# A change to a kernel

A Trainium2 kernel in raw Bass. Each change is traced through the code before it is run; then its result is given, and at the end why.

## The inputs

From the reference program:

~~~python
D_MODEL = 1024
BATCH = 1
SEQ = 1024
DEPTH = 1
DEC_BATCH = 8
DEC_SEQ = 4
PAST_LEN = 512
PAGE_SIZE = 128
MIX_WIDTH = D_MODEL
GDN_WIDTH = MIX_WIDTH // 2
GDN_HEADS = 4
GDN_DK = GDN_WIDTH // GDN_HEADS
GDN_DV = GDN_WIDTH // GDN_HEADS
GDN_CONV = 4
GDN_CHUNK = 64
DIFF_WIDTH = MIX_WIDTH - GDN_WIDTH
DIFF_HEADS = 4
DIFF_DV = DIFF_WIDTH // DIFF_HEADS
DIFF_DQK = DIFF_DV // 2
Q_BLOCK = 128
D_FF = 2816
FFN_CONV = 3
EPS = 1e-6
COL_GDN_Z = 3 * GDN_WIDTH
COL_GDN_B = 4 * GDN_WIDTH
COL_GDN_A = COL_GDN_B + GDN_HEADS
COL_DIFF = COL_GDN_A + GDN_HEADS
IN_COLS = COL_DIFF + 3 * DIFF_WIDTH
kernel_name = 'hybrid_gdn_diffattn_step'
~~~

The reference program's inputs, by name, type and shape:

~~~text
x_prompt: float32 [1, 1024, 1024]
x_sample: float32 [8, 4, 1024]
state_gdn_conv: float32 [1, 8, 3, 1536]
state_gdn_S: float32 [1, 8, 4, 128, 128]
cache_k: float32 [1, 40, 128, 4, 128]
cache_v: float32 [1, 40, 128, 4, 128]
page_table: int32 [8, 4]
state_ffn_conv: float32 [1, 8, 2, 5632]
attn_norm_g: float32 [1, 1024]
w_in: float32 [1, 1024, 3592]
gdn_conv_w: float32 [1, 4, 1536]
gdn_A_log: float32 [1, 4]
gdn_dt_bias: float32 [1, 4]
gdn_out_norm_g: float32 [1, 128]
diff_q_norm_g: float32 [1, 64]
diff_k_norm_g: float32 [1, 64]
diff_lambda_q1: float32 [1, 64]
diff_lambda_k1: float32 [1, 64]
diff_lambda_q2: float32 [1, 64]
diff_lambda_k2: float32 [1, 64]
diff_subln_g: float32 [1, 128]
w_out: float32 [1, 1024, 1024]
ffn_norm_g: float32 [1, 1024]
w_up: float32 [1, 1024, 5632]
ffn_conv_w: float32 [1, 3, 5632]
ffn_conv_b: float32 [1, 5632]
w_down: float32 [1, 2816, 1024]
~~~

## The kernel

This version passes the check below. Parts that the changes do not touch are left out, as marked.

~~~python
import math
from contextlib import ExitStack
import concourse.bass as bass
from concourse import mybir
F32 = mybir.dt.float32
F32R = mybir.dt.float32r
BF16 = mybir.dt.bfloat16
I32 = mybir.dt.int32
ALU = mybir.AluOpType
ACT = mybir.ActivationFunctionType
AX = mybir.AxisListType
P = 128
D = 1024
KT = D // P
SEQ = 1024
NB = 8
NL = 4
NS = NB * NL
T = SEQ + NS
# ... lines 20 to 23 left out
HALF = 64
# ... lines 25 to 38 left out
NT = SEQ // P
# ... lines 40 to 51 left out
def r32(ap):
    return ap.bitcast(F32)
# ... lines 54 to 61 left out
        at = (self.top + 31) // 32 * 32
# ... lines 63 to 73 left out
def hybrid_step(nc, i, o):
    held = []
    def sem(name):
        held.append(nc.alloc_semaphore(name=name))
        return held[-1]
# ... lines 79 to 91 left out
        "ident": keep.sb("ident", [P, P]),
# ... lines 93 to 114 left out
    o_hi = o_split.at("o_hi", [P, KT, T], F32R, o_at)
    o_lo = o_split.at("o_lo", [P, KT, T], F32R, o_at + 4 * KT * T)
# ... lines 117 to 141 left out
def norm_and_projection(nc, i, o, c, feat, ba, x_hi, x_lo, x_scratch, z_scratch, z_out, sem):
# ... lines 143 to 199 left out
    ba_loaded, ba_split, ba_projected, ba_kept, ba_turned, ba_put = (
        sem(f"ba_{x}") for x in ("loaded", "split", "projected", "kept", "turned", "put"))
# ... lines 202 to 249 left out
    def bank(kind, x):
# ... lines 251 to 272 left out
    with nc.Block() as block:
        @block.sync
        def _(sp):
# ... lines 276 to 333 left out
        def _(pool):
            pool.sem_inc(state_put, CREDIT)
            pool.sem_inc(tail_kept, CREDIT)
            pool.memset(c["ident"][:, :], 0.0).then_inc(consts_zero, 1)
# ... lines 338 to 364 left out
            def square(j):
                t, g, _, _ = job(j)
# ... lines 367 to 387 left out
                nc.gpsimd.tensor_tensor(lo[:, :], sq[j % 2][:, :], r32(hi[:, :]), ALU.subtract).then_inc(sq_lo_made, 1)
# ... lines 389 to 391 left out
        def _(act):
# ... lines 393 to 412 left out
            def x_high(t):
                n = rows_of(t)
                act.wait_ge(valued, t + 1)
                nc.scalar.copy(x_hi[:, :, tokens(t)], value[t % 2][:, :, 0:n]).then_inc(x_hi_done, 1)
            def high(n, s):
                act.wait_ge(loaded[s], high_loaded(n, s))
                act.wait_ge(projected, done(n - 2))
                nc.scalar.activation(w_hi[s][:, :, :], raw[s][:, :, :], ACT.Copy).then_inc(split_hi, 1)
# ... lines 421 to 466 left out
            def keep_ba(g):
# ... lines 468 to 470 left out
                nc.scalar.copy(ba_T[:, g * TG:(g + 1) * TG], small[0:4 * H, g % 2, 0:TG]).then_inc(ba_kept, 1)
            def square_root(j):
                _, _, _, e = job(j)
# ... lines 474 to 478 left out
            def keep_rows(p):
# ... lines 480 to 483 left out
                nc.scalar.copy(tok[p % NTOK][0:n, :], small[0:n, bank("rows", p), :]).then_inc(tok_kept, 1)
# ... lines 485 to 493 left out
            for n in range(K0, NTILE):
# ... lines 495 to 501 left out
                if n < V0 or Q0 <= n < Z0:
# ... lines 503 to 507 left out
                    nc.scalar.copy(feat[:, t, :].rearrange("p (g t) -> p g t", g=NG), psum[s][:, :, 0:TG]).then_inc(evacuated, 1)
                elif n < Q0:
# ... lines 510 to 512 left out
                    nc.scalar.copy(buf[:, n - V0, 0:T].rearrange("p (g t) -> p g t", g=NG), psum[s][:, :, 0:TG]).then_inc(evacuated, 1)
                else:
# ... lines 515 to 518 left out
                    nc.scalar.copy(acc[s][:, 0:T].rearrange("p (g t) -> p g t", g=NG), psum[s][:, :, 0:TG]).then_inc(evacuated, 1)
                    act.wait_ge(evacuated, done(n))
                    nc.scalar.dma_start(z_scratch[:, n - Z0, :], acc[s][:, 0:T]).then_inc(z_out[s], 16)
# ... lines 522 to 531 left out
        def _(dve):
# ... lines 533 to 535 left out
            def low(n, s):
                dve.wait_ge(split_hi, done(n))
                nc.vector.tensor_tensor(w_lo[s][:, :, :], raw[s][:, :, :], r32(w_hi[s][:, :, :]),
                                        ALU.subtract).then_inc(split_lo, 1)
# ... lines 540 to 553 left out
            def keep_raw(t):
                n = rows_of(t)
                for half in range(2):
                    dve.wait_ge(raw_turned, 2 * t + half + 1)
                    nc.vector.tensor_copy(xT[:, half * 4:half * 4 + 4, tokens(t)],
                                          raw_bank(t, half).rearrange("p (k t) -> p k t", k=4)[:, :, 0:n]).then_inc(raw_kept, 1)
# ... lines 560 to 580 left out
            nc.vector.tensor_tensor(ba_w[:, :, 2 * H:4 * H], ba_raw[:, :, :], r32(ba_w[:, :, 0:2 * H]), ALU.subtract).then_inc(ba_split, 1)
# ... lines 582 to 602 left out
            def keep_gates():
                turned = small[:, 1, 0:(NT + 1) * 4 * H].rearrange("p (t x c) -> p t x c", x=2, c=2 * H)
                dve.wait_ge(ba_turned, 1)
                nc.vector.tensor_copy(ba[:, 0:NT, :], turned[:, 0:NT, 0, :]).then_inc(ba_put, 1)
                nc.vector.tensor_copy(ba[0:NS, NT, :], turned[0:NS, NT, 0, :]).then_inc(ba_put, 1)
                dve.wait_ge(ba_put, 2)
                nc.vector.tensor_tensor(ba[:, 0:NT, :], turned[:, 0:NT, 1, :], ba[:, 0:NT, :], ALU.add).then_inc(ba_put, 1)
                nc.vector.tensor_tensor(ba[0:NS, NT, :], turned[0:NS, NT, 1, :], ba[0:NS, NT, :], ALU.add).then_inc(ba_put, 1)
# ... lines 611 to 633 left out
            def head_scale(j):
                t, g, gain, _ = job(j)
# ... lines 636 to 641 left out
            for n in range(K0, NTILE):
                if n + 2 < NTILE:
                    low(n + 2, n % 2)
                if n == K0:
# ... lines 646 to 648 left out
                    for x in range(2):
                        half = slice(x * HALF, (x + 1) * HALF)
                        nc.vector.tensor_copy(halves_r[half, half], c["ones"][half, half]).then_inc(ones_put, 1)
# ... lines 652 to 663 left out
        def _(pe):
            pe.sem_inc(projected, CREDIT)
            def raw_turn(t):
                n = rows_of(t)
                pe.wait_ge(x_loaded[t], 16)
                for half in range(2):
                    if t >= 2:
                        pe.wait_ge(raw_kept, 2 * t + half - 3)
# ... lines 672 to 691 left out
            nc.tensor.transpose(psum[0][:, 0, 0:20], rows[:, :], c["ident"][0:20, 0:20]).then_inc(rows_turned, 1)
# ... lines 693 to 702 left out
            for j in range(3 * H):
                half, at = j // (3 * H // 2), j % (3 * H // 2)
# ... lines 705 to 756 left out
            def sum_squares(j):
                _, _, _, e = job(j)
# ... lines 759 to 765 left out
                nc.tensor.matmul(small[:, bank("job", j), 0:TG], summed[:, :], lo[:, :], start=False, stop=True).then_inc(sq_summed, 1)
# ... lines 767 to 820 left out
def level_masks(pool, mask, levels, n, made, turned=False, first=0):
# ... lines 822 to 843 left out
def delta_and_attention(nc, i, o, c, feat, ba, key_in, at_scratch, dd_scratch, z_out, S_out, sem):
# ... lines 845 to 881 left out
    turned, block_kept, multiplied, out_kept = (sem(f"a_{n}") for n in ("block_turned", "block_kept", "multiplied", "out_kept"))
    beg_ready, qg_ready = sem("c_beg_ready"), sem("c_qg_ready")
    cut = sem("c_cut")
# ... lines 885 to 896 left out
    NC = NT
# ... lines 898 to 903 left out
    for _, qb in units:
# ... lines 905 to 935 left out
    def cols(h, b, at=0):
# ... lines 937 to 955 left out
    with nc.Block() as block:
        @block.sync
        def _(sp):
# ... lines 959 to 995 left out
        def _(pool):
# ... lines 997 to 1049 left out
        def _(pe):
# ... lines 1051 to 1081 left out
                    mm = nc.tensor.matmul(chain[0][:, h * P:(h + 1) * P], beta(n)[:, h:h + 1].to_broadcast([P, P]), c["ident"][:, :],
                                          start=True, stop=True)
# ... lines 1084 to 1101 left out
                    mm = nc.tensor.transpose(side[:, h * P:(h + 1) * P], feat[:, H + h, toks(n)], c["ident"][:, :])
# ... lines 1103 to 1110 left out
                    mm = nc.tensor.transpose(side[:, h * P:(h + 1) * P], feat[:, 2 * H + h, toks(n)], c["ident"][:, :])
# ... lines 1112 to 1199 left out
            def scores(a):
# ... lines 1201 to 1204 left out
                half = [slice(x * HALF, (x + 1) * HALF) for x in range(2)]
# ... lines 1206 to 1214 left out
            def turn_map(a, g):
# ... lines 1216 to 1221 left out
                for j in range(group_size(a, g)):
                    b = 4 * g + j
                    mm = nc.tensor.transpose(turned_ps[:, j, :], e[a % NE][0][:, b * P:(b + 1) * P], c["ident"][:, :])
                mm.then_inc(turned, 1)
# ... lines 1226 to 1288 left out
            for _ in range(8):
                nc.tensor.matmul(turned_ps[:, :, :], ident16[:, :], over(ident16[:, :], 1, [P, 4, P]), start=True, stop=True)
        @block.scalar
        def _(act):
            nc.scalar.preload_act_table(ACT.Exp)
            def keep_gcum(n):
                act.wait_ge(C_done, n + 1)
                nc.scalar.copy(gcum[:, :], chain[1][:, 0:H]).then_inc(gcum_kept, 1)
# ... lines 1297 to 1309 left out
            def keep_map(a, g):
                if g == 0 and a >= 1:
                    act.wait_ge(multiplied, a)
                act.wait_ge(turned, groups_until(a, g) + 1)
                k = group_size(a, g)
                nc.scalar.copy(mapT[:, 4 * g:4 * g + k, :], turned_ps[:, 0:k, :]).then_inc(block_kept, 1)
            def keep_out(a):
                h, qb = units[a]
                act.wait_ge(multiplied, a + 1)
                nc.scalar.copy(feat[:, 3 * H + h, toks(qb)], out_ps).then_inc(out_kept, 1)
                if a % NT == NT - 1 and h + 2 < H:
                    nc.scalar.dma_start(v[h % 2][:, :, :], v_rows[:, :, h + 2, :]).then_inc(v_in[h % 2], 16)
            def keep_M(n, level):
                act.wait_ge(M_done, NLV * n + level + 1)
                if level == 0:
                    ins = nc.scalar.copy(M[:, 0:H * 16], chain[0][:, 0:H * 16])
                else:
                    for rows in blocks_of(level):
                        kept = slice(0, H * (16 << level))
                        ins = nc.scalar.copy(M[second_half(rows), kept], chain[0][second_half(rows), kept])
                ins.then_inc(M_kept, 1)
            def keep_u(n):
                act.wait_ge(u_done, n + 1)
                nc.scalar.copy(u[:, :, :], heads(chain[0][:, :])).then_inc(u_kept, 1)
            def keep_w(n):
                act.wait_ge(w_done, n + 1)
                nc.scalar.copy(wT[:, :, :], heads(chain[1][:, :])).then_inc(w_kept, 1)
            def keep_o(n):
                act.wait_ge(o_done, n + 1)
                bank = side if n < NC - 1 else chain[0]
                nc.scalar.copy(feat[:, 0:H, toks(n)], heads(bank[:, :])).then_inc(o_kept, 1)
# ... lines 1341 to 1370 left out
        def _(dve):
# ... lines 1372 to 1492 left out
def sample_stage(nc, i, o, c, feat, ba, key_in, z_scratch, S_out, o_hi, o_lo, sem):
    o_part = 4 * KT * T
# ... lines 1495 to 1510 left out
    assert m.top >= c["free"] + 4 * T
# ... lines 1512 to 1546 left out
    NH = 2 * H
# ... lines 1548 to 1559 left out
    head_out = [feat[:, t if t < H else 2 * H + t, :] for t in range(NH)]
    zT = feat[:, 4 * H:5 * H, 0:SEQ]
    GROUPS = [slice(0, TG), slice(TG, 2 * TG), slice(2 * TG, SEQ), slice(SEQ, T)]
# ... lines 1563 to 1592 left out
    def first_cols(at, n=NS):
# ... lines 1594 to 1612 left out
    def rows_of_state(x):
        h, half = head_and_half(x)
        return state[:, :, :].rearrange("p (b h) v -> p b h v", h=H)[:, half * 4:half * 4 + 4, h, :]
    b_gate = ba[0:NS, NT, 0:H]
    g_gate = ba[0:NS, NT, H:2 * H]
    q, k, v = (feat[:, x * H:(x + 1) * H, SEQ:T] for x in range(3))
    def few(t):
        return feat[:, 3 * H:4 * H, SEQ + t * SB * NL:SEQ + (t + 1) * SB * NL]
    with nc.Block() as block:
        @block.sync
        def _(sp):
            sp.dma_start(state[:, :, :], i["state_gdn_S"][0].rearrange("b h k v -> k (b h) v")).then_inc(state_in, 16)
            for b in range(NK, NB):
# ... lines 1626 to 1628 left out
                if b == NK:
                    sp.dma_start(v_new[:, :], o["v_sample"].rearrange("a b l h d -> (a b l) (h d)")).then_inc(vn_in, 16)
                    sp.dma_start(z_few[:, :, :], z_scratch[:, :, SEQ:T]).then_inc(z_few_in, 16)
                    sp.dma_start(zT, z_scratch[:, :, 0:SEQ]).then_inc(z_in, 16)
# ... lines 1633 to 1645 left out
        def _(pool):
# ... lines 1647 to 1666 left out
            nc.gpsimd.tensor_tensor(row_b[:, :, :], over(c["ident"][0:NS, 0:NS], 1, R), over(b_gate, 2, R), ALU.mult
# ... lines 1668 to 1676 left out
            for t in range(NBT):
                for x in range(2):
                    lo = x * HALF
                    dst = q_pad[t][lo:lo + HALF, :].rearrange("p (h s r) -> p h s r", h=H, s=SB)[:, :, :, x * NL:(x + 1) * NL]
                    src = feat[lo:lo + HALF, 3 * H:4 * H, SEQ + t * SB * NL:SEQ + (t + 1) * SB * NL]
# ... lines 1682 to 1704 left out
            def load_values(b):
                for j in range(NPG):
                    src = load_page(pool, i, c, "cache_v", b, j)
                    if b < 4:
                        dst = feat[j:PAGE:NPG, H + 2 * b:H + 2 * b + 2, 0:SEQ]
# ... lines 1710 to 1720 left out
            def gate(g):
                for t in range(H):
                    pool.wait_ge(normed, NH * g + t + 1)
                    x = head_out[t][:, GROUPS[g]]
# ... lines 1725 to 1730 left out
        def _(pe):
            def delta_first():
                pe.wait_ge(rows_ready, 2)
                ones = c["ones"][0:NS, :]
                for h in range(H):
                    nc.tensor.matmul(first_cols(AT_GB, 1)[mine(h), :], up[:, :], g_gate[:, h:h + 1], start=True, stop=True)
                    nc.tensor.matmul(first_cols(AT_GB + 1, 1)[mine(h), :], c["ident"][0:NS, 0:NS], b_gate[:, h:h + 1], start=True, stop=True)
# ... lines 1738 to 1746 left out
            def delta_turns():
                for x, rows in enumerate((k, v)):
                    for h in range(H):
                        mm = nc.tensor.matmul(bank_b[mine(h), x * DH:(x + 1) * DH], rows[:, h, :], c["ident"][:, :], start=True, stop=True)
                mm.then_inc(pe_done, 1)
            def delta_turn_A():
                pe.wait_ge(dve_done, DV["PT"])
                for h in range(H):
                    mm = nc.tensor.matmul(bank_a[mine(h), 0:NS], AT[mine(h), :], c["ident"][mine(h), mine(h)], start=True, stop=True)
# ... lines 1756 to 1791 left out
            def delta_next(x):
                for y in (x, x + 1):
                    h, half = head_and_half(y)
# ... lines 1795 to 1799 left out
                    nc.tensor.matmul(S_bank(y)[:, :], kdec[mine(h), :], spread[mine(h), half, :, :], start=True, stop=True
                                     ).then_inc(pe_done, 1)
            def turn_delta():
                pe.wait_ge(dve_done, DV["o_scaled"])
                nc.tensor.transpose(bank_b[:, 0:P], o_rows[:, :], c["ident"][:, :]).then_inc(pe_done, 1)
# ... lines 1805 to 1807 left out
            def set_up():
                pe.wait_ge(made, 9)
                for t in range(NBT):
                    nc.tensor.transpose(fresh_ps[1][:, t * NS:(t + 1) * NS], maskT[:, t, :], c["ident"][0:NS, 0:NS])
                nc.tensor.matmul(fresh_ps[0][:, 0:1], sign_row[:, :], c["ones"][0:1, 0:1], start=True, stop=True).then_inc(setup_ps, 1)
            def turn_keys(b, spreads=None):
# ... lines 1814 to 1816 left out
                for h in range(H):
                    if 2 * b + h // 2 >= 1:
                        pe.wait_ge(key_kept[h % 2], 2 * b + h // 2)
                    for j in range(NPG):
                        mm = nc.tensor.transpose(key_ps[h % 2][:, j * PAGE:(j + 1) * PAGE], key_in[s][:, j, h * DH:(h + 1) * DH],
                                                 c["ident"][:, :])
# ... lines 1823 to 1839 left out
            def score_fresh(t):
# ... lines 1841 to 1844 left out
                for h in range(H):
                    mm = nc.tensor.matmul(fresh_ps[t][h * NR:(h + 1) * NR, 0:NS], q_few[t][:, h * NR:(h + 1) * NR], feat[:, 4 * H + h, SEQ:T],
                                          start=True, stop=True)
                mm.then_inc(fresh_scored, 1)
            def turn_map(t):
                pe.wait_ge(weighted, t + 1)
                for j in range(NPG):
                    nc.tensor.transpose(score[t][:, j * P:(j + 1) * P], e[t][:, j * PAGE:(j + 1) * PAGE], c["ident"][:, :])
                nc.tensor.transpose(fresh_ps[t][0:NS, 0:P], e[t][:, PAST:PAST + NS], c["ident"][:, :]).then_inc(map_turned, 1)
# ... lines 1854 to 1867 left out
            def turn_out(t):
                pe.wait_ge(out_kept, t + 1)
                for h in range(H):
                    mm = nc.tensor.transpose(fresh_ps[t][:, h * P:(h + 1) * P], out_rows[t][:, h * DH:(h + 1) * DH], c["ident"][:, :])
# ... lines 1872 to 1940 left out
        def _(act):
            nc.scalar.preload_act_table(ACT.Exp)
            def square(g, t):
# ... lines 1944 to 1946 left out
                nc.scalar.activation(sq[t % SET][:, 0:width(g)], head_out[t][:, GROUPS[g]], ACT.Square).then_inc(squared, 1)
            def keep_keys(b, first=False):
                for h in (0, 2):
# ... lines 1950 to 1952 left out
                    nc.scalar.copy(keyT[b % 2][:, h, :], key_ps[0][:, :]).then_inc(key_kept[0], 1)
# ... lines 1954 to 1962 left out
            def keep_out(t):
                act.wait_ge(multiplied, t + 1)
                nc.scalar.copy(out_rows[t], score[t][:, :]).then_inc(out_kept, 1)
# ... lines 1966 to 1971 left out
            def high(g):
                act.wait_ge(inverted, g + 1)
                if g >= 2:
                    act.wait_ge(spread_done, NH * (g - 1))
                nc.scalar.copy(roots_hi[g % 2][:, 0:width(g)], roots[:, 0:width(g)]).then_inc(hi_done, 1)
            keep_keys(0, first=True)
            act.wait_ge(pe_done, PE["first"])
            nc.scalar.copy(gb[:, :], first_cols(AT_GB, 2)).then_inc(act_done, 1)
# ... lines 1980 to 1988 left out
            for b in range(NB):
                if b == 1:
                    act.wait_ge(pe_done, PE["w"])
                    act.wait_ge(dve_done, DV["w_zero"])
                    nc.scalar.copy(own_tokens(w_pad[:, :, :]), bank_a[:, 0:P].rearrange("p (h b l) -> p h b l", h=H, b=NB)
# ... lines 1994 to 1998 left out
                if b < 2:
                    for t in range(SET):
                        square(b + 1, t)
                    high(b)
# ... lines 2003 to 2011 left out
                if b == 3:
                    high(2)
# ... lines 2014 to 2016 left out
                    nc.scalar.copy(o_rows[:, :], bank_a[:, 0:DH]).then_inc(act_done, 1)
# ... lines 2018 to 2024 left out
            def square_few(t):
                act.wait_ge(out_added, H * (t + 1))
                nc.scalar.activation(sq_few[t], few(t), ACT.Square).then_inc(few_squared, 1)
# ... lines 2028 to 2034 left out
            nc.scalar.copy(c["w_hi"][0][:, :, :], c["w_raw"][0][:, :, :]).then_inc(w_high, 1)
# ... lines 2036 to 2038 left out
            nc.scalar.copy(o_hi[:, 0, :], head_out[0]).then_inc(head_high, 1)
# ... lines 2040 to 2043 left out
        def _(dve):
# ... lines 2045 to 2053 left out
            def delta_masks():
                nc.vector.tensor_reduce(out=fold[:, :], in_=c["ident"][:, :].rearrange("p (h t) -> p t h", h=H), axis=AX.X, op=ALU.add
# ... lines 2056 to 2097 left out
            def spread_values():
                dve.wait_ge(dve_done, DV["vn"])
                W = [P, NB // 2, DH]
                for half in range(2):
                    nc.vector.tensor_tensor(spread[:, half, :, :], over(vn[:, :], 1, W), over(own[:, half * 4:half * 4 + 4], 2, W),
# ... lines 2103 to 2108 left out
            def delta_gate():
                dve.wait_ge(pe_done, PE["o_turned"])
                dve.wait_ge(z_made, H + 1)
                nc.vector.scalar_tensor_tensor(out=feat[:, 0:H, SEQ:T], in0=bank_b[:, 0:P].rearrange("p (h t) -> p h t", h=H),
                                               scalar=c["gain"][:, 0:1], in1=z_few[:, :, :], op0=ALU.mult, op1=ALU.mult
                                               ).then_inc(gated_few, 1)
            def norm_few(t):
# ... lines 2116 to 2118 left out
                nc.vector.scalar_tensor_tensor(out=few(t), in0=few(t), scalar=c["gain"][:, 1:2], in1=roots_few[t][:, :, :],
# ... lines 2120 to 2151 left out
            def add_rows(t):
                dve.wait_ge(out_turned, t + 1)
                for h in range(H):
                    own_rows = fresh_ps[t][:, h * P:(h + 1) * P].rearrange("p (s a x l) -> p s a l x", s=SB, x=2, l=NL)[:, :, h]
                    dst = feat[:, 3 * H + h, SEQ + t * SB * NL:SEQ + (t + 1) * SB * NL].rearrange("p (s l) -> p s l", l=NL)
# ... lines 2157 to 2160 left out
            def low(g):
                n = width(g)
                dve.wait_ge(hi_done, g + 1)
                nc.vector.tensor_tensor(roots_lo[g % 2][:, 0:n], roots[:, 0:n], r32(roots_hi[g % 2][:, 0:n]), ALU.subtract
                                        ).then_inc(lo_done, 1)
            def norm(use):
                g, t = use // NH, use % NH
                dve.wait_ge(spread_done, use + 1)
                x = head_out[t][:, GROUPS[g]]
# ... lines 2170 to 2176 left out
            for x in range(2):
                nc.vector.tensor_copy(spread_r[:, x * SET:(x + 1) * SET, :], over(c["ident"][:, x:P:NS], 2, [P, SET, P])
# ... lines 2179 to 2182 left out
            for b in range(NB):
                if b == 0:
                    delta_squared_A()
                if b == 1:
                    low(0)
                if b == 2:
                    low(1)
# ... lines 2190 to 2192 left out
                if b == 4:
                    maxes(0)
                    low(2)
# ... lines 2196 to 2225 left out
            nc.vector.tensor_tensor(c["w_lo"][0][:, :, :], c["w_raw"][0][:, :, :], r32(c["w_hi"][0][:, :, :]), ALU.subtract)
# ... lines 2227 to 2229 left out
            nc.vector.tensor_tensor(o_lo[:, 0, :], head_out[0], r32(o_hi[:, 0, :]), ALU.subtract)
# ... lines 2231 to 2233 left out
def output_and_mlp(nc, i, o, c, feat, o_hi, o_lo, o_at, feat_at, w_at, h_scratch, g_scratch, x_scratch, sem):
    m = Memory(nc, c["free"])
    hT = feat[:, H:3 * H, :]
    head_out = [feat[:, t if t < H else 2 * H + t, :] for t in range(2 * H)]
# ... lines 2238 to 2241 left out
    HK, HB = KT // 2, T // 2
    HQ = HB // 2
    PROMPT2 = SEQ - HB
# ... lines 2245 to 2249 left out
    def operand(name, at, n, width, parts):
        return tuple(m.at(f"{name}_{x}", [P, parts, width], F32R, at + (x == "lo") * n) for x in ("hi", "lo"))
    h_at = feat_at + 4 * H * T
    g2_at = h_at + 4 * KT * T + 96
    X_AT = {"P6": feat_at, "P1": g2_at, "P2": g2_at + OPB, "P5": o_at, "P7": o_at + OPB, "P4": o_at + 2 * OPB, "P3": o_at + 3 * OPB}
# ... lines 2255 to 2263 left out
    total = m.at("h_total", [P, T], F32, w_at + 44480)
# ... lines 2265 to 2270 left out
    prod = m.at("f_prod", [P, T], F32, h_at + 8640)
    pre = [m.at("f_pre0", [P, F_BUF], F32, h_at + 7 * 4 * T), m.at("f_pre1", [P, F_BUF], F32, h_at + 7 * 4 * T - 4320)]
    tail_tok = m.at("f_tail_tok", [F_TAIL, 2, 4 * P], F32, h_at + 7 * 4 * T - 4320 - 4096)
    pair = [m.ps(f"f_pair{b}", [P, 2, 512]) for b in range(4)]
    bank = [pair[b // 2][:, b % 2, :] for b in range(8)]
# ... lines 2276 to 2291 left out
    one, two = slice(0, HB), slice(HB, T)
    halves = (one, two)
# ... lines 2294 to 2302 left out
    C = m.at("dn_C", [P, KT, T], F32, h_at)
    y_rows = [m.at(f"y_rows{x}", [P, 4, P], F32, X_AT["P4"] + 2048 * x) for x in range(16)]
    few_rows = [m.at(f"y_few{x}", [NS, 4 * P], F32, X_AT["P5"] + 2048 * x) for x in range(2)]
# ... lines 2306 to 2324 left out
    o_hi_done, o_lo_done = sem("w_o_hi_done"), sem("w_o_lo_done")
# ... lines 2326 to 2328 left out
    x_hi_done, x_lo_done = ({n: sem(f"m_x{n}_{x}_done") for n in ORDER} for x in ("hi", "lo"))
# ... lines 2330 to 2334 left out
    pads, state_put, tail_kept = sem("f_pads"), sem("f_state_put"), sem("f_tail_kept")
    tap0, tap1, taps, activated, gated = (sem(f"f_{x}") for x in ("tap0", "tap1", "taps", "activated", "gated"))
    g_out = sem("g_out")
    tail_turned, tail_rows, tail_out = sem("f_tail_turned"), sem("f_tail_rows"), sem("f_tail_out")
# ... lines 2339 to 2344 stand in the diff
    LAST = FT - 1
    def tiles_of(q):
        return min(4, FT - 4 * q)
    def gathers(u):
# ... lines 2349 to 2369 stand in the diff
        @block.sync
        def _(sp):
            def load(u):
                s = u % 2
# ... lines 2374 to 2384 left out
            def store_h(u):
                n, half = u % KT, halves[u // KT]
                sp.wait_ge(unit_kept, u + 1)
                sp.dma_start(h_scratch[:, n, half], hT[:, n, half]).then_inc(h_out[u], 16)
# ... lines 2389 to 2451 left out
            for u in range(3, len(STEPS)):
# ... lines 2453 to 2464 left out
                for g in range(NG):
                    if u == FT * g + 12:
                        sp.dma_start(C[:, :, group_tokens(g)], h_scratch[:, :, group_tokens(g)]).then_inc(c_in[g], 16)
            for x, (what, f) in enumerate(Y_ORDER):
                sp.wait_ge(y_kept, x + 1)
                if what == "tails":
                    store_tails(NTG - 1)
                    continue
                if what == "few":
                    dst = o["y_sample"].rearrange("b l d -> (b l) d")[:, f * 4 * P:(f + 1) * 4 * P]
                    sp.dma_start(dst, few_rows[f][:, :]).then_inc(y_out, 16)
                else:
                    a = 0 if what == "a" else SEQ // 2
                    dst = o["y_prompt"][0, a:a + SEQ // 2, f * P:(f + 1) * P].rearrange("(b p) d -> p b d", p=P)
                    sp.dma_start(dst, y_rows[2 * f + (what == "b")][:, :, :]).then_inc(y_out, 16)
            sp.wait_ge(tail_out, 32 * NTG)
            sp.wait_ge(y_out, 16 * 18)
        @block.gpsimd
        def _(pool):
            sub, add = ALU.subtract, ALU.add
            def last_sums(p):
# ... lines 2486 to 2490 left out
                nc.gpsimd.tensor_tensor(S4, A12, S2, sub).then_inc(sums_made, 1)
            def difference(j):
                pool.wait_ge(scaled_h, KT + j + 1)
                pool.wait_ge(unit_done, NO)
                nc.gpsimd.tensor_tensor(t1[:, j, :], hT[:, j, two], hT[:, j, one], sub).then_inc(t1_made, 1)
            def last_sum(j):
                pool.wait_ge(x_lo_done["P2"], j + 1)
                pool.wait_ge(t2_made, j + 1)
                nc.gpsimd.tensor_tensor(hT[:, HK + j, one], hT[:, HK + j, one], hT[:, j, one], sub).then_inc(t4_made, 1)
# ... lines 2500 to 2505 left out
            def keep_tail(p, s):
                j = s * FT + p
                pool.wait_ge(kept, 5 * p + (3 if s else 5))
                nc.gpsimd.tensor_copy(tail[:, j, 0:F_PAD], pre[s][:, SEQ:SEQ + F_PAD])
# ... lines 2510 to 2528 left out
        def _(act):
            act.sem_inc(split_hi, CREDIT + 1)
            def high(u):
                s = u % 2
                if u >= 2:
# ... lines 2534 to 2541 stand in the diff
                if n:
                    act.wait_ge(gathered, gathers(u) - 1)
                nc.scalar.activation(square[:, :] if n else total[:, half], hT[:, n, half], ACT.Square).then_inc(squared, 1)
            def roots(x):
                act.wait_ge(totalled, x + 1)
                at = slice(x * NTB, (x + 1) * NTB)
                nc.scalar.activation(root[:, at], bank[7][0:TB, 480 + x * NTB:480 + (x + 1) * NTB], ACT.Sqrt, bias=c["eps"][0:TB, :], scale=1.0
                                     ).then_inc(rooted, 1)
            def x_high(name, j):
                hi, lo = xop[name]
                if name in ("P1", "P2", "P3"):
                    n, x = (j if name == "P1" else HK + j), (1 if name == "P3" else 0)
# ... lines 2554 to 2560 stand in the diff
                elif name == "P4":
                    act.wait_ge(t4_made, j + 1)
                    src = hT[:, HK + j, one]
                else:
                    act.wait_ge(t2_made if name == "P6" else t3_made, j + 1)
                    src = hT[:, j, one if name == "P6" else two]
# ... lines 2567 to 2573 stand in the diff
                if name in S_NTH:
                    act.wait_ge(sums_made, 4 * p + S_NTH[name])
                else:
                    act.wait_ge(up_in[name == "P4"], 16 * (p + 1))
                if s < WR:
                    if s >= 3:
                        act.wait_ge(unit_done, NO)
                    else:
                        act.wait_ge(rows_turned, 4)
                else:
# ... lines 2584 to 2594 stand in the diff
                    roots(0)
                if u in (10, 11):
                    x_high("P1", 2 * (u - 10))
                    x_high("P1", 2 * (u - 10) + 1)
# ... lines 2599 to 2607 left out
            def keep_u1(p):
# ... lines 2609 to 2613 left out
                nc.scalar.copy(by_bank(u1[:, :]), PX).then_inc(u1_kept, 1)
            def keep_11(p):
# ... lines 2616 to 2622 left out
                nc.scalar.copy(by_bank(pre[0][:, F_PAD:F_PAD + HB]), PX).then_inc(kept_11, 1)
# ... lines 2624 to 2637 left out
            def keep_tails(q):
                for s in range(2):
# ... lines 2640 to 2642 left out
                    nc.scalar.copy(tail_tok[:, s, 0:4 * P], bank[6 + s][0:F_TAIL, 0:4 * P]).then_inc(tail_rows, 1)
# ... lines 2644 to 2661 left out
            def b_high(u):
                g, k = STEPS[u]
                if u in NTH_W:
# ... lines 2665 to 2670 left out
                    nc.scalar.copy(dw[s][0][:, 0, :], w_in[x % NRAW][:, :])
# ... lines 2672 to 2683 left out
                nc.scalar.copy(dg[s][0][:, 0, :], g_in[u % NGRAW][:, :]).then_inc(b_hi, 1)
# ... lines 2685 to 2717 left out
            for x, (what, f) in enumerate(Y_ORDER):
                act.wait_ge(y_turned, x + 1)
                b = bank[y_bank(x)]
                if what == "tails":
                    for s in range(2):
                        nc.scalar.copy(tail_last[:, s, :], b[0:F_TAIL, s * 2 * P:(s + 1) * 2 * P]).then_inc(y_kept if s else tail_rows, 1)
                elif what == "few":
# ... lines 2725 to 2730 stand in the diff
            dve.sem_inc(split_lo, CREDIT + 1)
            def low(u):
                s = u % 2
                dve.wait_ge(split_hi, done(u))
                nc.vector.tensor_tensor(w_lo[s][:, :, :], raw[s][:, :, :], r32(w_hi[s][:, :, :]), sub).then_inc(split_lo, 1)
            def residual(u):
                n, half = u % KT, halves[u // KT]
# ... lines 2738 to 2740 left out
                h = by_bank(hT[:, n, half])
                nc.vector.tensor_tensor(h, pair[u % 2][:, :, 0:HQ], h, add).then_inc(unit_kept, 1)
            def gather(u):
                if u % KT == 0:
                    return
                half = halves[u // KT]
                dve.wait_ge(squared, u + 1)
                if gathers(u) > 1:
                    dve.wait_ge(gathered, gathers(u) - 1)
                nc.vector.tensor_tensor(total[:, half], total[:, half], square[:, :], add).then_inc(gathered, 1)
            def keep_rows(q):
# ... lines 2752 to 2760 stand in the diff
                nc.vector.reciprocal(root[:, at], root[:, at]).then_inc(inverted, 1)
                dve.wait_ge(inverted, x + 1)
                if x:
                    dve.wait_ge(spread, x)
                nc.vector.tensor_tensor(diag[:, :, :], over(c["ident"][0:TB, 0:TB], 1, [TB, NTB, TB]), over(root[:, at], 2, [TB, NTB, TB]), mult
                                        ).then_inc(diag_made, 1)
            def scale(x, n):
                dve.wait_ge(spread, x + 1)
                dve.wait_ge(h_out[KT * x + n], 16)
                h = by_bank(hT[:, n, halves[x]])
                nc.vector.scalar_tensor_tensor(out=h, in0=h, scalar=c["cols"][:, KT + n:KT + n + 1], in1=PW, op0=mult, op1=mult
                                               ).then_inc(scaled_h, 1)
            def x_low(name, j):
# ... lines 2774 to 2783 left out
                nc.vector.tensor_tensor(lo[:, j, :], src, r32(hi[:, j, :]), sub).then_inc(x_lo_done[name], 1)
            def token_sums(j):
                dve.wait_ge(t1_made, j + 1)
                dve.wait_ge(scaled_h, KT + HK + j + 1)
                nc.vector.tensor_tensor(hT[:, j, two], hT[:, HK + j, two], hT[:, j, two], sub).then_inc(t3_made, 1)
                dve.wait_ge(t3_made, j + 1)
                nc.vector.tensor_tensor(hT[:, j, one], hT[:, j, two], hT[:, j, one], add).then_inc(t2_made, 1)
            def first_sums(p):
# ... lines 2792 to 2797 left out
                nc.vector.tensor_tensor(S3, A11, A21, sub).then_inc(sums_made, 1)
                dve.wait_ge(sums_made, 4 * p + 1)
                nc.vector.tensor_tensor(S2, A22, S3, sub).then_inc(sums_made, 1)
            def up_low(s):
                dve.wait_ge(up_hi, s + 1)
# ... lines 2803 to 2813 stand in the diff
                    keep_rows(ROWS_TURN.index(u))
                if u == KT:
                    inverse(0)
                if KT < u <= KT + 4:
# ... lines 2818 to 2853 left out
            def second_half(p, s, u):
# ... lines 2855 to 2857 left out
                plus(x[:, a + HQ:F_PAD + SEQ], PZ[:, 1, 0:PROMPT2 - HQ], u[:, HQ:PROMPT2])
# ... lines 2859 to 2885 left out
            def gate(p):
# ... lines 2887 to 2890 left out
                nc.vector.tensor_tensor(prod[:, 0:SEQ], acc[0][:, 0:SEQ], acc[1][:, 0:SEQ], mult)
                nc.vector.tensor_tensor(prod[:, SEQ:T].rearrange("p (b l) -> p b l", b=NB), samples(acc[0], F_SAMPLE, F_PAD, 0, NL),
# ... lines 2893 to 2911 left out
            def b_low(u):
                dve.wait_ge(b_hi, u + 1)
                if u in NTH_W:
                    s = w_slot(u)
                    nc.vector.tensor_tensor(dw[s][1][:, 0, :], w_in[NTH_W[u] % NRAW][:, :], r32(dw[s][0][:, 0, :]), sub)
                s = u % NGOP
                nc.vector.tensor_tensor(dg[s][1][:, 0, :], g_in[u % NGRAW][:, :], r32(dg[s][0][:, 0, :]), sub).then_inc(b_lo, 1)
# ... lines 2919 to 2945 left out
            def b_keep(g, f):
# ... lines 2947 to 2953 left out
                nc.vector.tensor_tensor(C[:, f, at], bank[f][:, 0:TG], C[:, f, at], add).then_inc(b_kept, 1)
# ... lines 2955 to 2962 left out
            gate(LAST)
            for u in range(5, len(STEPS)):
                b_low(u)
# ... lines 2966 to 2971 stand in the diff
        def _(pe):
            PARTS = ((0, 0), (0, 1), (1, 0))
            def turn_rows(q):
                pe.wait_ge(rows_in, 48 * (q + 1))
                for j in range(Q):
                    mm = nc.tensor.transpose(bank[4 + q][:, j * NRW:(j + 1) * NRW], rows[:, j * P:(j + 1) * P], c["ident"][0:NRW, 0:NRW])
                mm.then_inc(rows_turned, 1)
            def totals(x):
# ... lines 2980 to 2982 left out
                for t in range(NTB):
                    a, b = x * HB + t * TB, 480 + x * NTB + t
                    mm = nc.tensor.matmul(bank[7][0:TB, b:b + 1], total[:, a:a + TB], c["ones"][:, 0:1], start=True, stop=True)
# ... lines 2986 to 2993 left out
            def unit(u):
                s, half = u % 2, u // KT
                pe.wait_ge(split_lo, done(u))
# ... lines 2997 to 3004 stand in the diff
                            mm = nc.tensor.matmul(pair[s][:, b, 0:HQ], (w_hi, w_lo)[w][s][:, k, :], (o_hi, o_lo)[t][:, k, a:a + HQ],
                                                  start=(k + x == 0), stop=(k == KT - 1 and x == 2))
                mm.then_inc(unit_done, 1)
# ... lines 3008 to 3053 left out
            def turn_tails(q):
                pe.wait_ge(tail_kept, 8 * q + 8)
                for s in range(2):
# ... lines 3057 to 3060 left out
                    for j in range(4):
                        mm = nc.tensor.transpose(bank[6 + s][0:F_TAIL, j * P:(j + 1) * P], tail[:, s * FT + 4 * q + j, :], c["ident"][:, :])
# ... lines 3063 to 3075 left out
            def b_free(g, f):
                if g:
                    pe.wait_ge(b_kept, KT * (g - 1) + f + 1)
# ... lines 3079 to 3086 left out
            def b_matmuls(u, f):
                g, k = STEPS[u]
                w_, g_ = dw[w_slot(u)], dg[u % NGOP]
                for x, (a, t) in enumerate(PARTS):
                    mm = nc.tensor.matmul(bank[f][:, 0:TG], w_[a][:, 0, f * P:(f + 1) * P], g_[t][:, 0, :],
                                          start=(k == KS[g][0] and x == 0), stop=(k == KS[g][-1] and x == 2))
                return mm
            for u in range(TAIL):
                g, k = STEPS[u]
                pe.wait_ge(b_lo, u + 1)
                for f in range(KT):
                    if k == KS[g][0]:
                        b_free(g, f)
                    mm = b_matmuls(u, f)
# ... lines 3101 to 3106 stand in the diff
                before = y_before(x)
                if before is not None:
                    pe.wait_ge(y_kept, before + 1)
                if what == "tails":
                    pe.wait_ge(tail_kept, 2 * FT)
                    for s in range(2):
# ... lines 3113 to 3123 stand in the diff
                mm.then_inc(y_turned, 1)
            turned = 0
            for f in range(KT):
                if f == 0:
                    pe.wait_ge(b_lo, len(STEPS))
                for u in range(TAIL, len(STEPS)):
                    mm = b_matmuls(u, f)
                mm.then_inc(b_out, 1)
# ... lines 3132 to 3139 stand in the diff
        'w_up', 'ffn_conv_w', 'ffn_conv_b', 'w_down']
_OUTS = [('y_prompt', (1, SEQ, D)), ('y_sample', (NB, NL, D)), ('gdn_conv_prompt', (1, 1, G_PAD, 3 * GW)),
         ('gdn_S_prompt', (1, 1, H, DH, DH)), ('k_prompt', (1, 1, SEQ, H, DH)), ('v_prompt', (1, 1, SEQ, H, DH)),
         ('ffn_conv_prompt', (1, 1, F_PAD, 2 * FF)), ('gdn_conv_sample', (1, NB, G_PAD, 3 * GW)),
         ('gdn_S_sample', (1, NB, H, DH, DH)), ('k_sample', (1, NB, NL, H, DH)), ('v_sample', (1, NB, NL, H, DH)),
         ('ffn_conv_sample', (1, NB, F_PAD, 2 * FF))]
def kernel(**inputs):
# ... lines 3147 to 3160 left out
    return tuple(r.results[0][f"out_{name}"] for name, _ in _OUTS)
~~~

## The check

Each version is built for the chip and then run in the instruction-level simulator with its race detector on. The run must end, and the outputs must be finite and agree with the reference within bounds. A version can fail by a data race, a semaphore race, a deadlock, NaN or inf, wrong values, a read of memory that it has not written, or a refusal by the build. The simulator fills memory that was never written with NaN and refuses most reads of bytes that still belong to an earlier tile.

## Change 1, to the kernel above

~~~diff
--- before.py
+++ after.py
@@ -2339,6 +2339,7 @@
     w_loaded, g_loaded = [sem(f"dn_w_loaded{s}") for s in range(NRAW)], [sem(f"dn_g_loaded{s}") for s in range(NGRAW)]
     b_hi, b_lo, b_done, b_out, b_kept = sem("dn_hi"), sem("dn_lo"), sem("dn_done"), sem("dn_out"), sem("dn_kept")
     c_in = [sem(f"dn_c_in{g}") for g in range(NG)]
+    few_turned, few_kept = sem("y_few_turned"), sem("y_few_kept")
     y_turned, y_kept, y_out = sem("y_turned"), sem("y_kept"), sem("y_out")
     ROWS_AT, ROWS_TURN = (1, 4, 6, 8), (2, 4, 6, 7)
     NTG = (FT + 3) // 4
@@ -2349,21 +2350,17 @@
         return u - u // KT
     def group_tokens(g):
         return slice(g * TG, (g + 1) * TG)
-    Y_ORDER, Y_DUE = [], []
-    for f in range(1, KT):
-        Y_ORDER += ([("b", f - 2)] if f > 1 else []) + [("a", f - 1)] + ([("tails", 0)] if f == 4 else []) + ([("few", 0)] if f == 5 else [])
-        Y_DUE += [f] * (len(Y_ORDER) - len(Y_DUE))
-    Y_ORDER += [("a", KT - 1), ("few", 1), ("b", KT - 2), ("b", KT - 1)]
-    Y_DUE += [KT] * 4
+    Y_PLAN = {1: [("a", 0, 0)], 2: [("a", 1, 1), ("b", 0, 0)], 3: [("a", 2, 2), ("b", 1, 1), ("a", 3, 0)],
+              4: [("a", 4, 3), ("tails", 0, 2), ("b", 2, 1), ("a", 5, 0)], 5: [("a", 6, 4), ("few", 0, 3), ("b", 3, 2), ("a", 7, 1)],
+              6: [("b", 4, 0), ("b", 5, 5)], 7: [("b", 6, 6), ("b", 7, 4)]}
+    Y_ORDER = [(what, f) for due in Y_PLAN for what, f, _ in Y_PLAN[due]]
+    Y_BANK = [b for due in Y_PLAN for _, _, b in Y_PLAN[due]]
+    Y_DUE = [due for due in Y_PLAN for _ in Y_PLAN[due]] + [KT]
+    FEW_BANK = 3
     def y_bank(x):
-        what, f = Y_ORDER[x]
-        if what == "tails":
-            return 0
-        if what == "few":
-            return 1 if f == 0 else 4
-        if (what, f) == ("b", 7):
-            return 5
-        return f
+        return Y_BANK[x]
+    def y_needs(what, f, b):
+        return KT * 2 + 1 + max(b, 4 * f + 3 if what == "few" else f if what == "b" else 0)
     def y_before(x):
         return max((z for z in range(x) if y_bank(z) == y_bank(x)), default=None)
     with nc.Block() as block:
@@ -2534,8 +2531,8 @@
                     act.wait_ge(loaded[s], 8 * (u - s))
                     act.wait_ge(unit_done, u - 1)
                 nc.scalar.copy(w_hi[s][:, :, :], raw[s][:, :, :]).then_inc(split_hi, 1)
-            def o_high(t):
-                nc.scalar.copy(o_hi[:, t, :], head_out[t]).then_inc(o_hi_done, 1)
+            def o_high(t, x):
+                nc.scalar.copy(o_hi[:, t, halves[x]], head_out[t][:, halves[x]]).then_inc(o_hi_done, 1)
             def square_of(u):
                 n, half = u % KT, halves[u // KT]
                 act.wait_ge(unit_kept, u + 1)
@@ -2554,7 +2551,7 @@
                     act.wait_ge(scaled_h, KT * x + n + 1)
                     src = hT[:, n, halves[x]]
                     if name != "P3":
-                        act.wait_ge(o_lo_done, KT - 1)
+                        act.wait_ge(o_lo_done, 2 * (KT - 1))
                 elif name == "P5":
                     act.wait_ge(t1_made, j + 1)
                     src = t1[:, j, :]
@@ -2567,7 +2564,7 @@
                 if name in ("P5", "P7", "P4", "P3"):
                     act.wait_ge(unit_done, NO)
                 if name == "P6":
-                    act.wait_ge(o_lo_done, KT - 1)
+                    act.wait_ge(o_lo_done, 2 * (KT - 1))
                 nc.scalar.copy(hi[:, j, :], src).then_inc(x_hi_done[name], 1)
             def up_high(s):
                 p, name = s // NP, order(s // NP)[s % NP]
@@ -2584,11 +2581,14 @@
                     act.wait_ge(multiplied, s - WR + 1)
                 nc.scalar.copy(wop[s % WR][0][:, :, :], W_OF[name]).then_inc(up_hi, 1)
             for t in range(1, KT):
-                o_high(t)
-            high(1)
+                o_high(t, 0)
+                if t == 4:
+                    high(1)
             nc.scalar.preload_act_table(ACT.Sqrt)
             for u in range(NO):
                 square_of(u)
+                if 1 <= u < KT:
+                    o_high(u, 1)
                 if u + 2 < NO:
                     high(u + 2)
                 if u == KT:
@@ -2725,6 +2725,8 @@
                     nc.scalar.copy(few_rows[f][:, :], b[0:NS, :]).then_inc(y_kept, 1)
                 else:
                     nc.scalar.copy(y_rows[2 * f + (what == "b")].rearrange("p b d -> p (b d)"), b[:, :]).then_inc(y_kept, 1)
+            act.wait_ge(few_kept, 1)
+            act.dma_start(o["y_sample"].rearrange("b l d -> (b l) d")[:, 4 * P:8 * P], few_rows[1][:, :]).then_inc(y_out, 16)
         @block.vector
         def _(dve):
             sub, add, mult = ALU.subtract, ALU.add, ALU.mult
@@ -2752,9 +2754,10 @@
                 dve.wait_ge(rows_turned, q + 1)
                 nc.vector.tensor_copy(col[:, q * Q:(q + 1) * Q, :].rearrange("p j r -> p (j r)"),
                                       bank[4 + q][:, 0:Q * NRW]).then_inc(rows_kept, 1)
-            def o_low(t):
-                dve.wait_ge(o_hi_done, t)
-                nc.vector.tensor_tensor(o_lo[:, t, :], head_out[t], r32(o_hi[:, t, :]), sub).then_inc(o_lo_done, 1)
+            def o_low(t, x):
+                dve.wait_ge(o_hi_done, (KT - 1) * x + t)
+                at = halves[x]
+                nc.vector.tensor_tensor(o_lo[:, t, at], head_out[t][:, at], r32(o_hi[:, t, at]), sub).then_inc(o_lo_done, 1)
             def inverse(x):
                 at = slice(x * NTB, (x + 1) * NTB)
                 dve.wait_ge(rooted, x + 1)
@@ -2803,11 +2806,14 @@
                 hi, lo = wop[s % WR]
                 nc.vector.tensor_tensor(lo[:, :, :], W_OF[order(s // NP)[s % NP]], r32(hi[:, :, :]), sub).then_inc(up_lo, 1)
             for t in range(1, KT):
-                o_low(t)
-            low(1)
+                o_low(t, 0)
+                if t == 6:
+                    low(1)
             for u in range(NO):
                 residual(u)
                 gather(u)
+                if 1 <= u < KT:
+                    o_low(u, 1)
                 if u + 2 < NO:
                     low(u + 2)
                 if u in ROWS_TURN:
@@ -2966,6 +2972,8 @@
                 if u % FT == 2 and u > FT:
                     for f in range(KT):
                         b_keep(u // FT - 1, f)
+            dve.wait_ge(few_turned, 1)
+            nc.vector.tensor_copy(few_rows[1][:, :], bank[FEW_BANK][0:NS, :]).then_inc(few_kept, 1)
             for f in range(KT):
                 b_keep(2, f)
         @block.tensor
@@ -2997,8 +3005,8 @@
                 if u >= 2:
                     pe.wait_ge(unit_kept, u - 1)
                 for k in range(KT):
-                    if u == 0 and k:
-                        pe.wait_ge(o_lo_done, k)
+                    if u % KT == 0 and k:
+                        pe.wait_ge(o_lo_done, (KT - 1) * half + k)
                     for x, (w, t) in enumerate(PARTS):
                         for b in range(2):
                             a = half * HB + b * HQ
@@ -3101,6 +3109,10 @@
                     if k == KS[g][-1] and f < KT - 1:
                         mm.then_inc(b_out, 1)
                 mm.then_inc(b_done, 1)
+            def few_columns(f, b):
+                for n in range(4):
+                    mm = nc.tensor.transpose(b[0:NS, n * P:(n + 1) * P], C[:, 4 * f + n, SEQ:T], c["ident"][:, :])
+                return mm
             def turn_y(x):
                 what, f = Y_ORDER[x]
                 b = bank[y_bank(x)]
@@ -3113,11 +3125,10 @@
                         for j in range(2):
                             mm = nc.tensor.transpose(b[0:F_TAIL, (2 * s + j) * P:(2 * s + j + 1) * P], tail[:, s * FT + FT - 2 + j, :], c["ident"][:, :])
                 elif what == "few":
-                    pe.wait_ge(b_kept, KT * 2 + 4 * f + 4)
-                    for n in range(4):
-                        mm = nc.tensor.transpose(b[0:NS, n * P:(n + 1) * P], C[:, 4 * f + n, SEQ:T], c["ident"][:, :])
+                    pe.wait_ge(b_kept, y_needs(what, f, y_bank(x)))
+                    mm = few_columns(f, b)
                 else:
-                    pe.wait_ge(b_kept, KT * 2 + max(f, y_bank(x)) + 1)
+                    pe.wait_ge(b_kept, y_needs(what, f, y_bank(x)))
                     t0 = 0 if what == "a" else 4
                     for t in range(4):
                         mm = nc.tensor.transpose(b[:, t * P:(t + 1) * P], C[:, f, (t0 + t) * P:(t0 + t + 1) * P], c["ident"][:, :])
@@ -3132,8 +3143,9 @@
                 while Y_DUE[turned] <= f:
                     turn_y(turned)
                     turned += 1
-            for x in range(turned, len(Y_ORDER)):
-                turn_y(x)
+            pe.wait_ge(b_kept, KT * 3)
+            pe.wait_ge(y_kept, len(Y_ORDER) - 3)
+            few_columns(1, bank[FEW_BANK]).then_inc(few_turned, 1)
 _INS = ['x_prompt', 'x_sample', 'state_gdn_conv', 'state_gdn_S', 'cache_k', 'cache_v', 'page_table', 'state_ffn_conv',
         'attn_norm_g', 'w_in', 'gdn_conv_w', 'gdn_A_log', 'gdn_dt_bias', 'gdn_out_norm_g', 'diff_q_norm_g', 'diff_k_norm_g',
         'diff_lambda_q1', 'diff_lambda_k1', 'diff_lambda_q2', 'diff_lambda_k2', 'diff_subln_g', 'w_out', 'ffn_norm_g',
~~~

### Trace

1. The hunks, in order.
- Semaphores `few_turned` and `few_kept` are added.
- `Y_PLAN` replaces the rules that built `Y_ORDER`, `Y_DUE` and `y_bank`. `y_needs` gives the `b_kept` threshold. `FEW_BANK = 3`.
- Scalar: `o_high(t, x)` splits the copy into token halves; `o_lo_done` waits go from 7 to 14; `high(1)` moves to `t == 4`, and second halves run at u = 1..7.
- Scalar tail: wait on `few_kept`, then the DMA of `few_rows[1]`, incrementing `y_out`.
- Vector: `o_low(t, x)` is split likewise; `low(1)` moves to `t == 6`.
- Vector tail: before the last `b_keep` loop, a wait on `few_turned` and a copy from bank 3 to `few_rows[1]`.
- Tensor: `unit` waits `(KT - 1) * half + k`; `few_columns` is factored out; `turn_y` uses `y_needs`; the tail now waits `b_kept` 24 and `y_kept` 15, then increments `few_turned`.

2. Y plan counts. Entries per due value 1..7 are 1, 2, 3, 4, 4, 2, 2, so `Y_ORDER` has 18 entries: eight "a", eight "b", one "few", one "tails". `Y_DUE` has 19 with the sentinel 8, so `while Y_DUE[turned] <= f` stops at `turned = 18` for f = 7. `y_out` receives 17 increments from the sync queue and one from the scalar queue, matching `sp.wait_ge(y_out, 16 * 18)`.

3. Does `y_needs` cover the data read? T = 1056 and groups are slices of TG, with `slice(2 * TG, SEQ), slice(SEQ, T)` in the sample stage; with NG = 3, TG is 352. Group 2 is tokens 704 to 1055. An "a" entry reads tokens 0..511, which are groups 0 and 1 only, so 17 + bank is enough. A "b" entry reads 512..1023 and uses max(b, f). "few" with f = 0 needs rows 0..3, giving 16 + 1 + 3 = 20. These thresholds cover their reads. ("a", 3, 0) waits for 17, and `y_before` makes it wait for the copy of the previous tenant of bank 0.

4. Out projection, first half. The scalar queue issues seven `o_high(t, 0)`, giving `o_hi_done` 1..7; `o_low(t, 0)` waits for 0 + t. `low(1)` after t = 6 waits on `split_hi` from `high(1)`, issued after t = 4 on the scalar queue, which depends on nothing later on vector among the printed lines. Unit 0 reads tokens 0..527 only and waits for `o_lo_done` k for tile k. That matches.

5. Second half. `o_high(u, 1)` for u = 1..7 follows `square_of(u)`, which needs `unit_kept` u + 1, and vector issues `residual(u)` before `o_low(u, 1)`, which waits `o_hi_done` 7 + u. Unit 8 has half = 1 and waits 7 + k for k = 1..7, the last being 14. Unit 7 has no wait for `o_lo_done` itself, and `o_high(u, 1)` and `o_low(u, 1)` stand behind nothing later than unit u, so progress from u = 1 to 7 is not circular. Unit 8 starts only with `unit_kept` 7, which precedes nothing it blocks. Tile 0 of both operands comes whole from the sample stage.

6. Do the residuals spoil the source of the late second half? `residual` writes `hT`, feat rows 4..11. `head_out` uses rows 0..3 and, from `2 * H + t`, rows 12..15. They are disjoint. `x_high` for P1, P2 and P6 waits for `o_lo_done` 14, which is reached after `o_low(7, 1)`. No printed line reuses the operand earlier.

7. The few rows. PE tail: `pe.wait_ge(b_kept, KT * 3)` is 24; `pe.wait_ge(y_kept, len(Y_ORDER) - 3)` is 15, so entries 0..14 are kept. Bank 3's last entry is ("few", 0, 3) at index 11. The transposes therefore enter a drained bank. On scalar, the DMA waits for `few_kept` 1 after the vector copy. The data chain is complete on its own terms.

8. Who produces `b_kept` 24? `b_keep` ends with `.then_inc(b_kept, 1)`. FT is 22 (2816 / 128). In the vector loop, `if u % FT == 2 and u > FT` runs `b_keep(u // FT - 1, f)` at u = 24 (group 0, `b_kept` to 8) and at u = 46 (group 1, to 16). Group 2 is kept only by the final loop, `for f in range(KT): b_keep(2, f)`, taking the count from 16 to 24.

9. Where does the new vector wait stand relative to that loop? The lines read, in order: `dve.wait_ge(few_turned, 1)`, the `tensor_copy` into `few_rows[1]`, then `for f in range(KT): b_keep(2, f)`. The vector queue is in order (the Trainium skill's VectorE and PSUM pages describe a strict FIFO), so none of the eight `b_keep(2, f)` can issue until `few_turned` is 1.

10. Who sets `few_turned`? Only `few_columns(1, bank[FEW_BANK]).then_inc(few_turned, 1)`, the last instruction of the tensor queue, behind `pe.wait_ge(b_kept, KT * 3)`. It needs 24 and the count stands at 16. This is a closed cycle: vector waits for tensor, tensor waits for vector.

11. Does tensor even get that far? At f = 1, `turn_y(0)` for ("a", 0, 0) waits for `b_kept` 16 + 1 + 0 = 17. The count is 16, so the tensor queue already stops there. Scalar then sits at `y_turned` 1 and sync at `y_kept` 1.

12. Could another increment break it? The threshold in `b_free`, `KT * (g - 1) + f + 1`, and the threshold 17 for the first entry fit a count with no credit. The printed lines show no other increment of `b_kept` or `few_turned`; the body parts left out around `b_keep` belong to the same vector program. A credit would moreover void the guard on the banks.

13. Weighing. The output-projection split closes on the `o_lo_done` waits, and the Y plan closes on `y_needs` and `y_before`. The vector wait placed before `b_keep(2, f)` is a cycle on every schedule, independent of timing. The forecast is that the run stops with tensor waiting on `b_kept` 17 and vector on `few_turned` 1, a deadlock.

Verdict before the run: it deadlocks (chance of passing: 2 in 100).

### Result

The version deadlocked.

~~~text
DeadlockException: Deadlock detected!
simulate(): machine quiescent with 53 timeline(s) still parked — deadlock:
  core 0 I-10406: parked on SemWait { wait: SyncWait { sync_type: semaphore, id: 193, ant_name: Some("y_kept"), wait_mode: sem_ge_imm, wait_value: Some(1), wait_reg: None }, receive_overhead_ns: 0 }
  core 0 I-12298: parked on SemWait { wait: SyncWait { sync_type: semaphore, id: 192, ant_name: Some("y_turned"), wait_mode: sem_ge_imm, wait_value: Some(1), wait_reg: None }, receive_overhead_ns: 8 }
  core 0 I-14019: parked on SemWait { wait: SyncWait { sync_type: semaphore, id: 190, ant_name: Some("y_few_turned"), wait_mode: sem_ge_imm, wait_value: Some(1), wait_reg: None }, receive_overhead_ns: 7 }
[cut]
~~~

## Trying a fix

Steps 8 to 11 found it: the cut message shows sync on `y_kept` 1, scalar on `y_turned` 1, vector on `y_few_turned` 1. The repair must let all eight `b_keep(2, f)` precede the vector wait, since the tail transposes read their sums; a lower threshold would not.

~~~diff
--- before.py
+++ after.py
@@ -2973,8 +2973,8 @@
                     for f in range(KT):
                         b_keep(u // FT - 1, f)
+            for f in range(KT):
+                b_keep(2, f)
             dve.wait_ge(few_turned, 1)
             nc.vector.tensor_copy(few_rows[1][:, :], bank[FEW_BANK][0:NS, :]).then_inc(few_kept, 1)
-            for f in range(KT):
-                b_keep(2, f)
         @block.tensor
         def _(pe):
~~~

The eight keeps now take `b_kept` from 16 to 24, so tensor can turn all 18 entries, pass `y_kept` 15 and raise `few_turned`; vector, then scalar, follow. Bank 3 is drained by entry 11, and `y_out` gets 17 + 1 increments of 16. The risk is a race or wrong bank in the new Y plan that the stop hid, but the printed thresholds cover every tenant. Chance of passing: 91 in 100.

The patched version passed the check.

The pass confirms that the cycle is gone: all 18 entries and the tail turn complete, and the outputs agree. The patch cures the fault; it drops no wait and gives up no part of the change. The split projection and the new bank plan passed only together with it, so neither is proven alone. The patched version was not run on a chip.

## Why change 1 failed

The rule: on an in-order queue, a wait must not stand before the instructions that its own signal depends on. The vector queue is strict FIFO by the PSUM page of the Trainium skill. Before the change no printed wait on that queue stood between the earlier keeps and the `b_keep(2, f)` loop for the sake of the last turns.

A chip would hang as well (not run): the skill's hangs page lists unsatisfiable semaphore waits as a cause.

The trace in hindsight. The forecast was right, for the right cause. Steps 8 to 11 decided it, and they hold.

Step 9 rests on the queue being strict FIFO, and the vector queue is. It names the VectorE page for this wrongly; the pages that state it are the PSUM page and the TensorE page. The message is cut before any line for the tensor queue, so its stop at `b_kept` 17 in step 11 is read from the code; scalar on `y_turned` 1 agrees with it.

Steps 5, 6 and 8 lean on left-out lines (the reuse of `feat`, the body of `b_keep`, the length of `STEPS`). Step 12 assumed no credit on `b_kept`. The scalar wait for the first turn fits that. The patched version keeps the split projection, the plan and the new bank order unchanged, so those doubts close in the simulator only.

To carry over. When a wait and a copy are added near the end of an in-order engine queue, trace which counts the awaited increment needs, and check that their producers stand before the new wait on that same queue.
